# A change to a kernel

A Trainium2 kernel in Tile. Each change is traced through the code before it is run; then its result is given, and at the end why.

## The inputs

From the reference program:

~~~python
D_MODEL = 1024
BATCH = 1
SEQ = 1024
DEPTH = 1
SSM_D_INNER = D_MODEL
SSM_HEAD_DIM = 64
SSM_HEADS = SSM_D_INNER // SSM_HEAD_DIM
SSM_GROUPS = 4
SSM_D_STATE = 128
SSM_CONV = 4
SSM_CHUNK = 128
SSM_CONV_DIM = SSM_D_INNER + 2 * SSM_GROUPS * SSM_D_STATE
SB_HEAD_DIM = 128
SB_HEADS = 4
SB_QBLK = 128
NSA_HEAD_DIM = 64
NSA_Q_HEADS = 8
NSA_KV_HEADS = 2
CMP_STRIDE = 16
CMP_LEN = 2 * CMP_STRIDE
SEL_BLOCK = 64
N_SEL = 8
WINDOW = 512
NSA_QBLK = 32
D_FF = 11 * D_MODEL // 4
FFN_CONV = 3
NORM_EPS = 1e-6
NEG = -1e30
BIG = 1e30
IN_SPLIT_SIZES = (SSM_D_INNER, SSM_CONV_DIM, SSM_HEADS, 3 * SB_HEADS * SB_HEAD_DIM,
                  NSA_Q_HEADS * NSA_HEAD_DIM, 6 * NSA_KV_HEADS * NSA_HEAD_DIM, 3 * NSA_Q_HEADS, 3 * D_MODEL)
D_IN = sum(IN_SPLIT_SIZES)
kernel_name = "hybrid_ssd_stickbreak_nsa_block"
~~~

The reference program's inputs, by name, type and shape:

~~~text
x: float32 [1, 1024, 1024]
pre_mix_norm: float32 [1, 1024]
w_in: float32 [1, 1024, 9000]
ssm_conv_w: float32 [1, 4, 2048]
ssm_conv_b: float32 [1, 2048]
ssm_dt_bias: float32 [1, 16]
ssm_a_log: float32 [1, 16]
ssm_d: float32 [1, 16]
ssm_norm: float32 [1, 1024]
cmp_pos_k: float32 [1, 32, 64]
cmp_w1_k: float32 [1, 2048, 64]
cmp_w2_k: float32 [1, 64, 64]
cmp_pos_v: float32 [1, 32, 64]
cmp_w1_v: float32 [1, 2048, 64]
cmp_w2_v: float32 [1, 64, 64]
w_br_ssm: float32 [1, 1024, 1024]
w_br_sb: float32 [1, 512, 1024]
w_br_nsa: float32 [1, 512, 1024]
w_out: float32 [1, 1024, 1024]
post_mix_norm: float32 [1, 1024]
pre_ffn_norm: float32 [1, 1024]
ffn_w_up: float32 [1, 1024, 5632]
ffn_conv_w: float32 [1, 3, 5632]
ffn_conv_b: float32 [1, 5632]
ffn_w_down: float32 [1, 2816, 1024]
post_ffn_norm: float32 [1, 1024]
~~~

## The kernel

This version passes the check below. Parts that the changes do not touch are left out, as marked.

~~~python
import itertools
from contextlib import ExitStack
import numpy as np
import concourse.bass as bass
import concourse.tile as tile
from concourse import mybir
from concourse._compat import with_exitstack
F32 = mybir.dt.float32
R32 = mybir.dt.float32r
BF = mybir.dt.bfloat16
AF = mybir.ActivationFunctionType
OP = mybir.AluOpType
AX = mybir.AxisListType.X
PSUM = bass.MemoryType.PSUM
DRAM = bass.MemoryType.DRAM
T = 1024
DM = 1024
EPS = 1e-6
NEG = -1e30
# ... lines 20 to 22 left out
PV_PRE, PV_FFN, PV_SSM, PV_D, PV_CW, PV_CB, PV_FW, PV_FB, PV_PM, PV_PF = np.cumsum(
    [0, 8, 8, 8, 8, 64, 16, 132, 44, 8]).tolist()
PV_N = PV_PF + 8
C_ID, C_TI, C_MD, C_ME, C_TS, C_NT, C_NO = [128 * i for i in range(7)]
C_N = 7 * 128
def consts():
# ... lines 29 to 42 left out
    aug = np.zeros((2, 64, T), f)
# ... lines 44 to 64 left out
    add = np.where(valid, np.where(forced, f(1e30), f(0)), f(NEG)).astype(f)
# ... lines 66 to 69 left out
def layout(a):
# ... lines 71 to 92 left out
    wfm = units(w, np.concatenate(cols))
# ... lines 94 to 110 left out
    up = g["ffn_w_up"]
    dn = g["ffn_w_down"]
    dns = [units(dn[c * 128:(c + n) * 128], ar(DM)) for c, n in DOWN]
    out.update(
        xT=np.ascontiguousarray(x.T), wfm=wfm, pv=np.ascontiguousarray(pv),
        hv=np.ascontiguousarray(np.stack([g["ssm_dt_bias"], g["ssm_a_log"]])),
        pos=np.ascontiguousarray(np.tile(np.stack([g["cmp_pos_k"], g["cmp_pos_v"]]).transpose(2, 0, 1), (2, 1, 1))
                                 .reshape(128, 64)),
        w1=np.ascontiguousarray(np.stack([g["cmp_w1_k"], g["cmp_w1_v"]]).reshape(2, 32, 64, 64)
                                .transpose(0, 2, 1, 3)),
        w2=np.ascontiguousarray(np.stack([g["cmp_w2_k"], g["cmp_w2_v"]])),
        wb_ssm=units(g["w_br_ssm"], ar(DM)), wb_sb=units(g["w_br_sb"], ar(DM)),
        wb_nsa=units(g["w_br_nsa"], ar(DM)), wo=units(g["w_out"], ar(DM)),
# ... lines 124 to 141 stand in the diff
    dram = ctx.enter_context(tc.tile_pool(name="scratch", reuse_waits="tile", bufs=1, space=DRAM))
    wp = ctx.enter_context(tc.tile_pool(name="w", reuse_waits="tile", bufs=1))
    TABLE = "natural_log_exp_and_others"
    nc.scalar.preload_act_table_set(TABLE)
    tab = cp.tile([128, C_N], F32, name="tab")
    pv = cp.tile([128, PV_N], F32, name="pv")
    ones = cp.tile([128, 128], F32, name="ones")
    V.memset(ones, 1.0)
    ident = tab[:, C_ID:C_ID + 128]
    tri_i = tab[:, C_TI:C_TI + 128]
    rtab = cp.tile([128, 384], R32, name="rtab")
    tri_s_r, neg_tri_r, neg_one_r = [rtab[:, 128 * i:128 * (i + 1)] for i in range(3)]
    def rsqrt_mean(r, v, ps, n):
        V.tensor_scalar(v, ps, 1.0 / n, EPS, op0=OP.mult, op1=OP.add)
        act(r, v, AF.Ln)
        act(r, r, AF.Exp, scale=-0.5)
        V.tensor_tensor(v, v, r, op=OP.mult)
        V.tensor_tensor(v, v, r, op=OP.mult)
        V.tensor_scalar(v, v, -0.5, 1.5, op0=OP.mult, op1=OP.add)
        V.tensor_tensor(r, r, v, op=OP.mult)
    def sigmoid(dst, src):
        act(dst, src, AF.Exp, scale=-1.0)
        act(dst, dst, AF.Ln, bias=1.0)
        act(dst, dst, AF.Exp, scale=-1.0)
    def pvc(base, i, n=1):
        return pv[:, base + i:base + i + n]
    scr = {}
    def scratch(name, shape):
        scr[name] = dram.tile(shape, F32, name=name, tag=name)
        return scr[name]
    y_d = scratch("y_d", [16 * 128, T])
    g_d = scratch("g_d", [24 * 128, T])
# ... lines 174 to 187 stand in the diff
        out = []
        for h in halves:
            ps = pool.tile([128, 512], F32, name="dense", tag="dense")
            for k in range(nk):
                s = slice(k * 128, (k + 1) * 128)
                for a, b in ((hi, 0), (hi, 1), (lo, 0)):
# ... lines 194 to 199 stand in the diff
        n = len(taps) - 1
        act(o[:, hs(h)], ps, AF.Identity, bias=bias, scale=taps[0])
        if h == 0:
            V.tensor_copy(halo[:, :n], ps[:, 512 - n:])
        for d in range(1, n + 1):
            V.scalar_tensor_tensor(o[:, h * 512 + d:(h + 1) * 512], ps[:, :512 - d], taps[d],
                                   o[:, h * 512 + d:(h + 1) * 512], op0=OP.mult, op1=OP.add)
            if h == 1:
                V.scalar_tensor_tensor(o[:, 512:512 + d], halo[:, n - d:n], taps[d], o[:, 512:512 + d],
                                       op0=OP.mult, op1=OP.add)
# ... lines 210 to 212 left out
    h_lo = hp.tile([128, 8, T], R32, name="h_lo")
    psd = st1.enter_context(tc.tile_pool(name="psd", reuse_waits="tile", bufs=2, space=PSUM))
    psa = st1.enter_context(tc.tile_pool(name="psa", reuse_waits="tile", bufs=1, space=PSUM))
    def h_rhs(k, h):
        s = slice(h * 512, (h + 1) * 512)
        return h_hi[:, k, s], h_lo[:, k, s]
    PS_BUFS = dict(s=2, t=2, o=1, b=1)
    def ps_(tag, dt=F32):
        return psa.tile([128, 512], dt, name="ps_" + tag, tag=tag, bufs=PS_BUFS[tag])
    def ps_s():
        return ps_("s")
    def ps_t():
# ... lines 225 to 232 stand in the diff
    tmw = start.enter_context(tc.tile_pool(name="tm_w", side="right", reuse_waits="tile", bufs=1))
    n1 = ExitStack()
    n1p = n1.enter_context(tc.tile_pool(name="n1", side="right", reuse_waits="tile", bufs=1))
    def load_x(h):
        xs = []
        for k in range(8):
            x = n1p.tile([128, 512], F32, name=f"x{k}", bufs=2)
            nc.sync.dma_start(x, A["xT"][k * 128:(k + 1) * 128, hs(h)])
            xs.append(x)
        return xs
    def norm(h, xs):
        ps = psd.tile([128, 512], F32, name="dense", tag="dense")
        for k in range(8):
            sq = n1p.tile([128, 512], F32, name="sq", bufs=2)
# ... lines 247 to 255 left out
    def load_tm(ci):
        ws = []
        n = 2 * (TM_CHUNKS[ci][1] - TM_CHUNKS[ci][0])
        for p in range(4):
            raw = tmw.tile([128, 592], F32, name="traw", bufs=2)[:, :n]
            nc.sync.dma_start(raw, A[f"wtm{ci}"][p])
            hi = tmw.tile([128, 592], R32, name="thi", bufs=4)[:, :n]
            lo = tmw.tile([128, 592], R32, name="tlo", bufs=4)[:, :n]
# ... lines 264 to 268 left out
    nc.sync.dma_start(pv, A["pv"])
# ... lines 270 to 272 left out
    nc.sync.dma_start(tab, A["c_tab"])
    norm(1, xs[1])
    n1.close()
    V.tensor_copy(rtab, tab[:, C_TS:C_TS + 384])
    U_CMP, U_SB, U_SSM, U_GATE = 0, 2, 14, 38
    def unit_steps(u, evict):
        w = load_w(A["wfm"][u], 1024)
        for h in range(2):
# ... lines 281 to 286 stand in the diff
        def take(self, n):
            for _ in itertools.islice(self.g, n):
                pass
        def rest(self):
# ... lines 291 to 307 stand in the diff
    nsa_stage(nc, tc, nsa, locals(), start)
    nsa.close()
    sb = ExitStack()
    sb_stage(nc, tc, sb, locals())
    sb.close()
    ssd = ExitStack()
# ... lines 314 to 322 left out
def nsa_stage(nc, tc, es, env, start):
    E = L(env)
    A, act, V, P, mm, tr, fl = E.A, E.act, E.V, E.P, E.mm, E.tr, E.fl
    ident, ps_s, ps_t, ps_o, ps_b, ps_tb = E.ident, E.ps_s, E.ps_t, E.ps_o, E.ps_b, E.ps_tb
    kp = es.enter_context(tc.tile_pool(name="nsa_k", reuse_waits="tile", bufs=1))
    qtm = kp.tile([128, 8, 512], F32, name="qtm")
    V1 = kp.tile([128, 8, 2, 2, 65], F32, name="V1")
    sg = kp.tile([128, 8, 24], F32, name="sg")
    KC = [kp.tile([128, 128], F32, name=f"KC{g}") for g in range(2)]
    VC = [kp.tile([128, 128], F32, name=f"VC{g}") for g in range(2)]
# ... lines 333 to 346 left out
    wk = early.enter_context(tc.tile_pool(name="nsa_w", side="right", reuse_waits="tile", bufs=1))
# ... lines 348 to 351 left out
    def token_major(ci, ws):
        n = TM_CHUNKS[ci][1] - TM_CHUNKS[ci][0]
        for t in range(8):
            ps = (ps_s, ps_t)[t % 2]() if ci == 0 else ps_s()
            for k in range(8):
                hi, lo = ws[k // 2]
# ... lines 358 to 375 left out
    for s in range(2):
# ... lines 377 to 388 left out
        def evict(h, ps):
            for b in range(2):
                V.tensor_tensor(kk[b][:, :, h * 32:(h + 1) * 32], ps.rearrange("p (c l) -> p l c", l=16),
                                pos[:, s, b * 16:(b + 1) * 16, None].to_broadcast([128, 16, 32]), op=OP.add)
        for _ in E.unit_steps(E.U_CMP + s, evict):
# ... lines 394 to 401 left out
        pt = ps_b()
# ... lines 403 to 407 left out
        for g in range(2):
            dst = (KC if s == 0 else VC)[g]
# ... lines 410 to 424 left out
    kg = es.enter_context(tc.tile_pool(name="nsa_kg", reuse_waits="tile", bufs=1))
    K1s = [[kg.tile([128, T], R32, name=f"K1_{g}_{a}") for a in range(2)] for g in range(2)]
    K2s = [[kg.tile([128, T], R32, name=f"K2_{g}_{a}") for a in range(2)] for g in range(2)]
# ... lines 428 to 432 left out
    def keys(g):
        K1, K2 = K1s[g], K2s[g]
# ... lines 435 to 453 left out
    nc.sync.dma_start(hv, bass.AP(tensor=A["hv"].tensor, offset=A["hv"].offset, ap=[[0, 128], [16, 2], [1, 16]]))
    dz = wk.tile([128, 8, 16], F32, name="dz")
    V.tensor_tensor(dz, dtr[:, :, 0:16], hv[:, 0:1, :].to_broadcast([128, 8, 16]), op=OP.add)
    da = wk.tile([128, 8, 16], F32, name="da")
    act(da, dz, AF.Abs)
    act(da, da, AF.Exp, scale=-1.0)
    act(da, da, AF.Ln, bias=1.0)
# ... lines 461 to 473 stand in the diff
    start.close()
    wk = es.enter_context(tc.tile_pool(name="nsa_q", reuse_waits="tile", bufs=2))
    def compressed(g, i):
        qs = qtm[:, i, g * 256:(g + 1) * 256]
        pq = ps_b()
        for a in range(2):
# ... lines 480 to 485 stand in the diff
        bias = wk.tile([128, 256], F32, name="cbias")
        nc.sync.dma_start(bias, A["c_bias"][g * 8 + i])
        p = wk.tile([128, 4, 64], F32, name="cp")
        pf = p.rearrange("p h n -> p (h n)")
        V.tensor_tensor(pf, ps, bias, op=OP.add)
        m4 = wk.tile([128, 8], F32, name="m4")
        V.tensor_reduce(m4[:, :4], p, axis=AX, op=OP.max)
        V.tensor_tensor(p, p, m4[:, :4, None].to_broadcast([128, 4, 64]), op=OP.subtract)
        act(pf, pf, AF.Exp)
        V.tensor_reduce(m4[:, 4:8], p, axis=AX, op=OP.add)
        V.reciprocal(m4[:, 4:8], m4[:, 4:8])
        V.tensor_tensor(p, p, m4[:, 4:8, None].to_broadcast([128, 4, 64]), op=OP.mult)
        if i == 0:
            V.tensor_scalar(pf, pf, some, None, op0=OP.mult)
        aug = wk.tile([128, 4, 32], BF, name="aug", bufs=3)
        P.memset(aug, 0.0)
        P.tensor_copy(aug[:, :, 0:3], qa[:, i, g * 4:(g + 1) * 4, :])
        if i >= 4:
            imp = wk.tile([128, 64], F32, name="imp")
            V.tensor_reduce(imp, p.rearrange("p h n -> p n h"), axis=AX, op=OP.add)
            im = wk.tile([128, 16], F32, name="im")
            iv = imp.rearrange("p (b r) -> p b r", r=4)
            V.tensor_reduce(im, iv, axis=AX, op=OP.add)
            V.tensor_tensor(im[:, 0:15], im[:, 0:15], iv[:, 1:16, 0], op=OP.add)
            V.tensor_tensor(im, im, fa[:, i, 0, :], op=OP.mult)
            V.tensor_tensor(im, im, fa[:, i, 1, :], op=OP.add)
            top = wk.tile([128, 8], F32, name="top")
            V.max(top, im)
            left = wk.tile([128, 16], F32, name="left")
# ... lines 515 to 536 stand in the diff
            tr(p1[:, h * 128:(h + 1) * 128], qd[:, h].rearrange("p a d -> p (a d)"), ident)
# ... lines 538 to 553 stand in the diff
                parts = [(lo, hi)] if hi - lo <= 512 else [(lo, lo + (hi - lo) // 256 * 128),
                                                          (lo + (hi - lo) // 256 * 128, hi)]
                for n, (c0, c1) in enumerate(parts):
                    pm = ps_t()
                    w = c1 - c0
                    edge = a == 1 and i >= 4 and c0 == lo
                    last = c1 == hi
                    mm(pm[:, :w], Q1[0:96, h * 128:(h + 1) * 128], K1[a][0:96, c0:c1], start=True,
                       stop=not (edge or last))
                    if edge:
                        mm(pm[:, 0:128], ident_b, mask_e, start=False, stop=not last)
# ... lines 565 to 570 stand in the diff
        MM = wk.tile([128, 4, 32], BF, name="MM")
        P.memset(MM, 0.0)
# ... lines 573 to 594 stand in the diff
                                channel_multiplier=-1)
            elif a == 1 and kb == i - 4:
# ... lines 597 to 660 stand in the diff
    A, act, V, P, mm, tr, fl = E.A, E.act, E.V, E.P, E.mm, E.tr, E.fl
    ident, ps_s, ps_t, ps_o, ps_b = E.ident, E.ps_s, E.ps_t, E.ps_o, E.ps_b
    hd = es.enter_context(tc.tile_pool(name="sb_h", reuse_waits="tile", bufs=2))
    wk = es.enter_context(tc.tile_pool(name="sb_w", reuse_waits="tile", bufs=2))
    def project(h, res):
        q_hi = hd.tile([128, T], R32, name="q_hi")
        q_lo = hd.tile([128, T], R32, name="q_lo")
        k_hi = hd.tile([128, T], R32, name="k_hi")
        k_lo = hd.tile([128, T], R32, name="k_lo")
        v = hd.tile([128, 8, 128], F32, name="v")
        res.extend((q_hi, q_lo, k_hi, k_lo, v))
# ... lines 672 to 679 left out
        def ev_v(c, ps):
            vT = hd.tile([128, 512], F32, name="vT")
            act(vT, ps, AF.Copy)
            pt = E.psd.tile([128, 512], F32, name="dense", tag="dense")
# ... lines 684 to 689 left out
    def chain(h, c, ps_z, ps_out, q_hi, q_lo, k_hi, k_lo, v):
        def tl(nm, dt=F32, bufs=None):
            return wk.tile([128, 512], dt, name=nm, tag=f"{nm}{c}", bufs=bufs)
        po = ps_out()
# ... lines 694 to 696 left out
        for kb in range(top, -1, -1):
            j = kb - 4 * c
            c0 = min(max(j, 0) * 128, 256)
            qs = slice(c * 512 + c0, (c + 1) * 512)
            ks = slice(kb * 128, (kb + 1) * 128)
            dg = slice(c0, (j + 1) * 128)
            def strict(x):
                if j >= 0:
                    P.affine_select(x[:, dg], x[:, dg], pattern=[[1, (j + 1) * 128 - c0]], compare_op=OP.is_ge,
                                    fill=0.0, base=c0 - 128 * j - 1, channel_multiplier=-1)
            pz = ps_z()
# ... lines 708 to 721 left out
            for n, (l, r) in enumerate(terms):
                mm(pz[:, c0:], l, r[:, c0:], start=False, stop=n == len(terms) - 1, skip_group_check=True)
            if kb > 0:
                if kb == top:
                    P.memset(R[:, :c0], 0.0)
                    P.tensor_copy(R[:, c0:], a[:, c0:])
                else:
                    P.tensor_tensor(R[:, c0:], R[:, c0:], a[:, c0:], op=OP.add)
                Rs = (tl("r_hi", R32), tl("r_lo", R32))
                act(Rs[0], R, AF.Copy)
                V.tensor_tensor(Rs[1], R, fl(Rs[0]), op=OP.subtract)
            yield
            act(a[:, c0:], pz[:, c0:], AF.Exp)
# ... lines 735 to 741 stand in the diff
        gens = [chain(h, 1, ps_s, ps_o, *qkv), chain(h, 0, ps_t, ps_b, *qkv)]
        n = m = 0
        while gens:
            for x in list(gens):
                if len(gens) == 2 and x is gens[1] and n % 2:
                    continue
                if next(x, 0) == 0:
                    gens.remove(x)
                m += 1
                if m % SB_FILL == 0:
                    fill.take(1)
            n += 1
    st = [[] for _ in range(4)]
    E.Fill(project(0, st[0])).rest()
    g0, g1 = N_GATES
    cut = [g0 + (g1 - g0) * n // 4 for n in range(5)]
    for h in range(4):
        more = [project(h + 1, st[h + 1])] if h < 3 else []
        fill = E.Fill(*more, E.gates(cut[h], cut[h + 1]))
        attend(h, fill, *st[h])
        fill.rest()
def ssd_stage(nc, tc, es, env):
    E = L(env)
    A, act, V, P, mm, tr, fl = E.A, E.act, E.V, E.P, E.mm, E.tr, E.fl
    ident, ps_s, ps_t, ps_o, ps_b, pvc = E.ident, E.ps_s, E.ps_t, E.ps_o, E.ps_b, E.pvc
# ... lines 767 to 772 stand in the diff
    def project(q, res):
        for u in range(6):
            o = gi.tile([128, T], F32, name=f"ssm{u}")
            res.append(o)
            if u < 4:
                cu = q * 4 + u
                halo = wk.tile([128, 4], F32, name="halo")
            def evict(h, ps):
                x = o[:, E.hs(h)]
                if u < 4:
                    E.conv(o, h, ps, [pvc(PV_CW, 4 * cu + 3 - d) for d in range(4)], pvc(PV_CB, cu), halo)
                tmp = wk.tile([128, 512], F32, name="ssm_t")
                silu(x, x if u < 4 else ps, tmp)
            yield from E.unit_steps(E.U_SSM + 6 * q + u, evict)
    def scan(q, fill, x0, x1, B, C, z0, z1):
# ... lines 788 to 790 left out
        hs = slice(4 * q, 4 * q + 4)
        tb = tri_i[:, None, :].to_broadcast([128, 4, 128])
        def front(c):
# ... lines 794 to 801 left out
            pt = ps_t()
# ... lines 803 to 809 left out
            cb = wk.tile([128, 128], F32, name="cb")
            V.tensor_tensor(cb, pt[:, 384:512], tri_i, op=OP.mult)
            W = wk.tile([128, 4, 128], F32, name="W")
# ... lines 813 to 820 left out
        def back(c, cs, xdt, W, Bt, xe):
# ... lines 822 to 827 left out
            if c < 7:
                pst = pb[:, 256:512]
                mm(pst, Bt, xe.rearrange("p h d -> p (h d)"), start=True, stop=True)
                if c == 0:
                    V.tensor_copy(sf, pst)
                else:
                    V.tensor_tensor(state, state, E.eend[:, c, hs, None].to_broadcast([128, 4, 64]), op=OP.mult)
                    V.tensor_tensor(sf, sf, pst, op=OP.add)
            po = ps_o()
            for h in range(4):
                o = po[(h % 2) * 64:(h % 2 + 1) * 64, (h // 2) * 128:(h // 2 + 1) * 128]
                mm(o, xdt[:, h, :], W[:, h, :], start=h < 2, stop=c == 0, skip_group_check=True)
            if c > 0:
# ... lines 841 to 847 stand in the diff
        st = front(0)
# ... lines 849 to 855 stand in the diff
            act(zs[n], xs[n], AF.Square)
        P.tensor_tensor(z0, z0, z1, op=OP.add)
        for h in range(2):
            s = slice(h * 512, (h + 1) * 512)
            ps = ps_s()
            mm(ps, E.ones, z0[:, s], start=True, stop=True)
            E.rsqrt_mean(z1[:, s], z0[:, s], ps, 256)
        for n in range(2):
            V.scalar_tensor_tensor(xs[n], xs[n], pvc(PV_SSM, 2 * q + n), z1, op0=OP.mult, op1=OP.mult)
            r0 = (2 * q + n) * 128
            nc.sync.dma_start(E.y_d[r0:r0 + 128, :], xs[n])
# ... lines 867 to 878 stand in the diff
    load_w, fm_unit = E.load_w, E.fm_unit
# ... lines 880 to 887 stand in the diff
    hs = E.hs
    br = ExitStack()
    yp = br.enter_context(tc.tile_pool(name="y", reuse_waits="tile", bufs=9))
    bt = br.enter_context(tc.tile_pool(name="br", reuse_waits="tile", bufs=2))
    def load_y(k):
        raw = bt.tile([128, T], F32, name="yraw")
        nc.sync.dma_start(raw, E.y_d[k * 128:(k + 1) * 128, :])
        hi = yp.tile([128, T], R32, name="yhi")
        lo = yp.tile([128, T], R32, name="ylo")
        act(hi, raw, AF.Copy)
        V.tensor_tensor(lo, raw, fl(hi), op=OP.subtract)
        return hi, lo
    part = {}
    for n, (br_i, k0, nk, src) in enumerate(((2, 12, 4, "wb_nsa"), (1, 8, 4, "wb_sb"), (0, 0, 8, "wb_ssm"))):
        ys = [load_y(k0 + k) for k in range(nk)]
        for j in range(8):
            pss = fm_unit(psd, load_w(A[src][j], nk * 128), lambda k, h: [y[:, hs(h)] for y in ys[k]], nk)
            e = bt.tile([128, T], F32, name="ge")
            nc.sync.dma_start(e, E.g_d[(br_i * 8 + j) * 128:(br_i * 8 + j + 1) * 128, :])
            for h in range(2):
# ... lines 908 to 914 left out
                elif n == 2:
                    P.tensor_tensor(b, part[h, j], b, op=OP.add)
                    hi, lo = mix[h, j] = hi_t(), lo_t()
                    act(hi, b, AF.Copy)
                    V.tensor_tensor(lo, b, fl(hi), op=OP.subtract)
    br.close()
    op = ExitStack()
    ow = op.enter_context(tc.tile_pool(name="ow", reuse_waits="tile", bufs=2))
    for h in range(2):
        o = ow.tile([128, 8, 512], F32, name="o")
        ss = ow.tile([128, 512], F32, name="oss")
        def sumsq(j, src):
            if j == 0:
                act(ss, src, AF.Square)
# ... lines 929 to 935 stand in the diff
            r = ow.tile([128, 512], F32, name="orstd")
            E.rsqrt_mean(r, ss, ps, DM)
            return r
        for j in range(8):
            ps, = fm_unit(psd, load_w(A["wo"][j], 1024), lambda k, _: mix[h, k], 8, halves=(h,))
            act(o[:, j, :], ps, AF.Copy)
# ... lines 942 to 1000 stand in the diff
            for k in range(nf):
                for n, (a, b) in enumerate(((hi, 0), (hi, 1), (lo, 0))):
                    mm(ps[:, :W], a[:, k * 128:(k + 1) * 128], ms[k][b][:, s], start=k == 0 and n == 0,
# ... lines 1004 to 1024 stand in the diff
    arrays = layout(inputs)
    arrays.update(consts())
    nc = bacc.Bacc("TRN2", target_bir_lowering=False, num_devices=1)
    A = {k: nc.dram_tensor("in_" + k, v.shape, mybir.dt.from_np(v.dtype), kind="ExternalInput").ap()
         for k, v in arrays.items()}
    outT = nc.dram_tensor("out_0_dram", (DM, T), F32, kind="ExternalOutput").ap()
    with tile.TileContext(nc) as tc:
        trunk(tc, A, outT)
    r = run_bass_kernel_spmd(nc, [{"in_" + k: v for k, v in arrays.items()}], core_ids=[0])
    return np.ascontiguousarray(r.results[0]["out_0_dram"].T)[None]
~~~

## The check

Each version is built for the chip and then run in the instruction-level simulator with its race detector on. The run must end, and the outputs must be finite and agree with the reference within bounds. A version can fail by a data race, a semaphore race, a deadlock, NaN or inf, wrong values, a read of memory that it has not written, or a refusal by the build. The simulator fills memory that was never written with NaN and refuses most reads of bytes that still belong to an earlier tile. Tile gives a tile its slot at its first write; tiles of one tag take their slots in the order in which the code first writes them, while other ready work may be reordered; a deadlock over slots is found when the kernel is built.

## Change 1, to the kernel above

~~~diff
--- before.py
+++ after.py
@@ -124,18 +124,28 @@
         wup=units(up, fch), **{f"wdn{i}": d for i, d in enumerate(dns)})
     return out
 TM_CHUNKS = [(0, 256), (256, 512), (512, 768), (768, 1064)]
-DOWN = [(0, 4), (4, 4), (8, 4), (12, 4), (16, 4), (20, 2)]
-N_GATES = (12, 17)
-NSA_FILL = (2, 2, 2, 2, 2, 1, 1, 0)
+DOWN = [(0, 4), (4, 4), (8, 4), (12, 4), (16, 2), (18, 4)]
+LAST = [(0, 512), (512, 768), (768, 1024)]
+N_GATES = (9, 14)
+NSA_FILL = (2, 0)
+NSA_SLOTS = 9
+NSA_LAG = 2
 SB_FILL = 3
 SSD_FILL = 2
+SSD_LAST = 4
+SSD_GATES = 4
 @with_exitstack
 def trunk(ctx: ExitStack, tc: tile.TileContext, A: dict, outT: bass.AP, dbg=None):
     nc = tc.nc
     act = nc.scalar.activation
     V, P = nc.vector, nc.gpsimd
-    mm = nc.tensor.matmul
-    tr = nc.tensor.transpose
+    in_order = [False]
+    def pe(f):
+        def g(*a, **k):
+            i = f(*a, **k)
+            return tc.keep_in_program_order(i) if in_order[0] else i
+        return g
+    mm, tr = pe(nc.tensor.matmul), pe(nc.tensor.transpose)
     def fl(ap):
         return ap.bitcast(F32)
     cp = ctx.enter_context(tc.tile_pool(name="const", reuse_waits="tile", bufs=1))
@@ -174,14 +184,12 @@
     x1_d = scratch("x1_d", [DM, T])
     if dbg is not None:
         dbg.update(scr)
-    def load_w(src, n, bufs=2, pool=None, raws=2):
-        pool = pool or wp
-        raw = pool.tile([128, n], F32, name="wraw", bufs=raws)
+    def load_w(src, n, tiles=None):
+        raw = wp.tile([128, n], F32, name="wraw", bufs=2)
         nc.sync.dma_start(raw, src)
-        hi = pool.tile([128, n], R32, name="whi", bufs=bufs)
-        lo = pool.tile([128, n], R32, name="wlo", bufs=bufs)
+        hi, lo = tiles or (wp.tile([128, n], R32, name="whi", bufs=2), wp.tile([128, n], R32, name="wlo", bufs=2))
         act(hi, raw, AF.Copy)
-        P.tensor_tensor(lo, raw, fl(hi), op=OP.subtract)
+        (V if tiles else P).tensor_tensor(lo, raw, fl(hi), op=OP.subtract)
         return hi, lo
     def fm_unit(pool, w, rhs, nk, halves=(0, 1)):
         hi, lo = w
@@ -194,6 +202,15 @@
                     mm(ps, a[:, s], rhs(k, h)[b], start=k == 0 and a is hi and b == 0, stop=k == nk - 1 and a is lo)
             out.append(ps)
         return out
+    def half_unit(pool, w, rhs, nk, h, out):
+        ps = pool.tile([128, 512], F32, name="dense", tag="dense")
+        out.append(ps)
+        hi, lo = w
+        for k in range(nk):
+            s = slice(k * 128, (k + 1) * 128)
+            for a, b in ((hi, 0), (hi, 1), (lo, 0)):
+                mm(ps, a[:, s], rhs(k, h)[b], start=k == 0 and a is hi and b == 0, stop=k == nk - 1 and a is lo)
+            yield
     def hs(h):
         return slice(h * 512, (h + 1) * 512)
     def conv(o, h, ps, taps, bias, halo):
@@ -225,8 +242,8 @@
         return ps_("t")
     def ps_o():
         return ps_("o")
-    def ps_b():
-        return ps_("b")
+    def ps_b(dt=F32):
+        return ps_("b", dt)
     def ps_tb():
         return ps_("t", BF)
     start = ExitStack()
@@ -281,6 +298,12 @@
             ps, = fm_unit(psd, w, h_rhs, 8, halves=(h,))
             evict(h, ps)
             yield
+    def fine_steps(u, evict):
+        w = load_w(A["wfm"][u], 1024)
+        for h in range(2):
+            out = []
+            yield from half_unit(psd, w, h_rhs, 8, h, out)
+            evict(h, out[0])
     class Fill:
         def __init__(self, *gens):
             self.g = itertools.chain(*gens)
@@ -291,17 +314,18 @@
             for _ in self.g:
                 pass
     gp = st1.enter_context(tc.tile_pool(name="gp", reuse_waits="tile", bufs=2))
-    def gates(j0, j1):
+    def gates(j0, j1, steps=unit_steps):
         for j in range(j0, j1):
             def evict(h, ps):
                 e = gp.tile([128, 512], F32, name="gate_e")
                 sigmoid(e, ps)
                 nc.sync.dma_start(g_d[j * 128:(j + 1) * 128, hs(h)], e)
-            yield from unit_steps(U_GATE + j, evict)
+            yield from steps(U_GATE + j, evict)
     keep = st1.enter_context(tc.tile_pool(name="keep", reuse_waits="tile", bufs=1))
     dt_t = keep.tile([128, 8, 16], F32, name="dt_t")
     dta_hi = keep.tile([128, 8, 16], R32, name="dta_hi")
     dta_lo = keep.tile([128, 8, 16], R32, name="dta_lo")
+    dta = keep.tile([128, 8, 16], F32, name="dta")
     eac = keep.tile([128, 8, 16], F32, name="eac")
     eend = keep.tile([128, 8, 16], F32, name="eend")
     nsa = ExitStack()
@@ -461,13 +485,8 @@
     V.scalar_tensor_tensor(E.dt_t, dz, 0.0, da, op0=OP.max, op1=OP.add)
     ea = wk.tile([128, 16], F32, name="ea")
     act(ea, hv[:, 1, :], AF.Exp)
-    dta = wk.tile([128, 8, 16], F32, name="dta")
+    dta = E.dta
     V.scalar_tensor_tensor(dta, E.dt_t, -1.0, ea[:, None, :].to_broadcast([128, 8, 16]), op0=OP.mult, op1=OP.mult)
-    df = dta.rearrange("p c h -> p (c h)")
-    for lhs, dst in ((E.tri_i, E.eac), (E.ones, E.eend)):
-        ps = ps_b()
-        mm(ps[:, :128], lhs, df, start=True, stop=True)
-        act(dst.rearrange("p c h -> p (c h)"), ps[:, :128], AF.Exp)
     V.tensor_copy(E.dta_hi, dta)
     V.tensor_tensor(E.dta_lo, dta, fl(E.dta_hi), op=OP.subtract)
     early.close()
@@ -480,6 +499,7 @@
             tr(pq[:, a * 128:(a + 1) * 128], qs[:, a * 128:(a + 1) * 128], ident)
         qT = wk.tile([128, 2, 128], F32, name="qT", bufs=1)
         act(qT.rearrange("p a b -> p (a b)"), pq[:, :256], AF.Copy)
+        yield
         ps = pq[:, 256:]
         for a in range(2):
             mm(ps[:, a * 128:(a + 1) * 128], qT[:, a, :], KC[g], start=True, stop=True)
@@ -515,22 +535,24 @@
             V.match_replace(left, in_to_replace=top, in_values=im, imm_value=-3e38)
             V.tensor_tensor(left, left, im, op=OP.is_equal)
             V.tensor_scalar(aug[:, :, 3:19], left[:, None, :].to_broadcast([128, 4, 16]), NEG, None, op0=OP.mult)
+        for _ in range(3):
+            yield
         pt = ps_b()
         for a in range(2):
             tr(pt[:, a * 128:(a + 1) * 128], pf[:, a * 128:(a + 1) * 128], ident)
         pT = wk.tile([128, 2, 128], F32, name="pT", bufs=1)
         act(pT.rearrange("p a b -> p (a b)"), pt[:, :256], AF.Copy)
+        yield
         po = pt[:, 256:]
         for a in range(2):
             mm(po[:, a * 128:(a + 1) * 128], pT[:, a, :], VC[g], start=True, stop=True)
         y = wk.tile([128, 4, 64], F32, name="yacc", bufs=4)
         V.tensor_tensor(y, po.rearrange("p (h d) -> p h d", h=4),
                         sg[:, i, g * 4:(g + 1) * 4, None].to_broadcast([128, 4, 64]), op=OP.mult)
-        return g, i, qs, aug, y
-    def operands(g, i, qs, aug, y):
+        yield
         Q1 = wk.tile([128, 512], R32, name="Q1", bufs=3)
         Q2 = wk.tile([128, 512], R32, name="Q2", bufs=3)
-        p1 = ps_t()
+        p1 = ps_b()
         qd = wk.tile([128, 4, 2, 64], F32, name="qd", tag="qd", bufs=1)
         V.tensor_copy(qd, qs.rearrange("p (h d) -> p h d", h=4)[:, :, None, :].to_broadcast([128, 4, 2, 64]))
         for h in range(4):
@@ -538,16 +560,20 @@
         act(Q2, p1, AF.Copy)
         act(Q1[0:64, :], p1[0:64], AF.Copy)
         V.tensor_tensor(Q2[64:128, :], p1[64:128], fl(Q2[64:128, :]), op=OP.subtract)
-        p2 = ps_tb()
+        yield
+        yield
+        p2 = ps_b(BF)
         for h in range(4):
             tr(p2[64:96, h * 128:(h + 1) * 128], aug[:, h, :], ident_b)
         V.tensor_copy(Q1[64:96, :], p2[64:96])
-        return g, i, Q1, Q2, y
-    def maxima(g, i, Q1, Q2, y):
+        res[g, i] = Q1, Q2, y
+    def maxima(g, i):
         K1 = K1s[g]
+        Q1 = res[g, i][0]
         k0s = (0, max(0, i - 4))
         mx = wk.tile([128, 4, 2, 2], F32, name="mx")
         P.memset(mx, -3e38)
+        count = 0
         for h in range(4):
             for a in range(2):
                 lo, hi = k0s[a] * 128, (i + 1) * 128
@@ -565,6 +591,9 @@
                     if last:
                         mm(pm[:, w - 128:w], ident_b, mask_d, start=False, stop=True)
                     V.tensor_reduce(mx[:, h, a, n:n + 1], pm[:, :w], axis=AX, op=OP.max)
+                    count += 1
+                    if count % 2 == 0:
+                        yield
         m = wk.tile([128, 4, 2], F32, name="m")
         V.tensor_reduce(m, mx, axis=AX, op=OP.max)
         V.tensor_scalar(m, m, -1.0, None, op0=OP.mult)
@@ -573,22 +602,20 @@
         mv = MM[:, :, 0:4].rearrange("p h (a s) -> p h a s", a=2)
         V.tensor_copy(mv[:, :, :, 0], m)
         V.tensor_tensor(mv[:, :, :, 1], m, mv[:, :, :, 0], op=OP.subtract)
+        yield
         p3 = ps_tb()
         for h in range(4):
             tr(p3[96:128, h * 128:(h + 1) * 128], MM[:, h, :], ident_b)
         V.tensor_copy(Q1[96:128, :], p3[96:128])
-        return g, i, Q1, Q2, y
-    anchor = [None]
-    def attend(g, i, Q1, Q2, y):
-        K1, K2 = K1s[g], K2s[g]
-        k0s = (0, max(0, i - 4))
-        todo = []
-        def score(a, kb):
+    def attend():
+        run = []
+        def score(g, i, a, kb):
+            Q1, Q2, _ = res[g, i]
             pz = ps_s()
             ks = slice(kb * 128, (kb + 1) * 128)
-            anchor[0] = mm(pz, K1[a][:, ks], Q1, start=True, stop=False)
-            mm(pz, K2[a][:, ks], Q2, start=False, stop=True)
-            w = wk.tile([128, 4, 128], F32, name="wT", bufs=3)
+            mm(pz, K1s[g][a][:, ks], Q1, start=True, stop=False)
+            mm(pz, K2s[g][a][:, ks], Q2, start=False, stop=True)
+            w = wk.tile([128, 4, 128], F32, name="wT", bufs=4)
             act(w.rearrange("p h q -> p (h q)"), pz, AF.Exp)
             if kb == i:
                 P.affine_select(w, w, pattern=[[0, 4], [1, 128]], compare_op=OP.is_ge, fill=0.0, base=0,
@@ -597,64 +624,80 @@
                 P.affine_select(w, w, pattern=[[0, 4], [-1, 128]], compare_op=OP.is_ge, fill=0.0, base=-1,
                                 channel_multiplier=1)
             return w
-        def value(a, kb, w):
-            if kb == k0s[a]:
-                po[a] = ps_o()
-            mm(po[a][:65], V1[:, kb, a, g, :], w.rearrange("p h q -> p (h q)"), start=(kb == k0s[a]),
-               stop=(kb == i))
+        def value(w, g, i, a, kb):
+            k0 = max(0, i - 4) if a else 0
+            if kb == k0:
+                po[0] = ps_o()
+            mm(po[0][:65], V1[:, kb, a, g, :], w.rearrange("p h q -> p (h q)"), start=(kb == k0), stop=(kb == i))
             if kb == i:
-                oT[a] = wk.tile([128, 512], F32, name="oT", bufs=2)
-                act(oT[a][:65], po[a][:65], AF.Copy)
-        def merge(a):
+                oT = wk.tile([128, 512], F32, name="oT", bufs=2)
+                act(oT[:65], po[0][:65], AF.Copy)
+                later.append((1, lambda: merge(oT, g, i, a)))
+        def merge(oT, g, i, a):
+            y = res[g, i][2]
             pb = ps_s()
             pbv = pb[:, :4 * 66].rearrange("p (h d) -> p h d", h=4)
             for h in range(4):
-                tr(pbv[:, h, 0:65], oT[a][:65, h * 128:(h + 1) * 128], ident[:65, :65])
+                tr(pbv[:, h, 0:65], oT[:65, h * 128:(h + 1) * 128], ident[:65, :65])
             f = wk.tile([128, 4], F32, name="of")
             V.reciprocal(f, pbv[:, :, 64])
             V.tensor_tensor(f, f, sg[:, i, (a + 1) * 8 + g * 4:(a + 1) * 8 + (g + 1) * 4], op=OP.mult)
             o = wk.tile([128, 4, 64], F32, name="ob")
             V.tensor_tensor(o, pbv[:, :, 0:64], f[:, :, None].to_broadcast([128, 4, 64]), op=OP.mult)
             V.tensor_tensor(y, y, o, op=OP.add)
-        po, oT = {}, {}
-        blocks = [(a, kb) for a in range(2) for kb in range(k0s[a], i + 1)]
-        n0 = i + 1
-        ws = []
-        for n, (a, kb) in enumerate(blocks):
-            ws.append(score(a, kb))
-            if n >= 1:
-                value(*blocks[n - 1], ws[n - 1])
-            if n == n0 + min(1, i):
-                merge(0)
-        value(*blocks[-1], ws[-1])
-        return g, i, y, lambda: merge(1)
-    def finish(g, i, y, merge):
-        merge()
-        pt = ps_s()
-        yf = y.rearrange("p h d -> p (h d)")
-        for a in range(2):
-            tr(pt[:, a * 128:(a + 1) * 128], yf[:, a * 128:(a + 1) * 128], ident)
-        yT = wk.tile([128, 2, 128], F32, name="yT", bufs=1)
-        act(yT.rearrange("p a b -> p (a b)"), pt[:, :256], AF.Copy)
-        r0 = (12 + 2 * g) * 128
-        nc.sync.dma_start(E.y_d[r0:r0 + 256, i * 128:(i + 1) * 128].rearrange("(a p) q -> p a q", p=128), yT)
+            if a == 1:
+                later.append((2, lambda: finish(g, i, y)))
+        def finish(g, i, y):
+            pt = ps_s()
+            yf = y.rearrange("p h d -> p (h d)")
+            for a in range(2):
+                tr(pt[:, a * 128:(a + 1) * 128], yf[:, a * 128:(a + 1) * 128], ident)
+            yT = wk.tile([128, 2, 128], F32, name="yT", bufs=1)
+            act(yT.rearrange("p a b -> p (a b)"), pt[:, :256], AF.Copy)
+            r0 = (12 + 2 * g) * 128
+            nc.sync.dma_start(E.y_d[r0:r0 + 256, i * 128:(i + 1) * 128].rearrange("(a p) q -> p a q", p=128), yT)
+        po, later, wait = [None], [], []
+        while True:
+            b = yield
+            now = [f for n, f in later if n == 0]
+            later[:] = [(n - 1, f) for n, f in later if n > 0]
+            wait.append(b and (score(*b), *b))
+            for f in now:
+                f()
+            b = yield
+            if len(wait) > NSA_LAG:
+                b = wait.pop(0)
+                if b:
+                    value(*b)
     order = [(g, i) for g in range(2) for i in range(8)]
-    fill = E.Fill(E.gates(0, N_GATES[0]))
-    ca, cb, cm = [], [], []
-    for n in range(-3, 16):
-        if n + 3 < 16:
-            ca.append(compressed(*order[n + 3]))
-        if 0 <= n + 2 < 16:
-            cb.append(operands(*ca.pop(0)))
-        if 0 <= n + 1 < 16:
-            cm.append(maxima(*cb.pop(0)))
-            if n == -1:
-                fill.take(4)
-        if n >= 0:
+    res = {}
+    fill = E.Fill(E.gates(0, N_GATES[0], E.fine_steps))
+    E.in_order[0] = True
+    att = attend()
+    next(att)
+    for n in range(-2, 17):
+        ga = compressed(*order[n + 2]) if 0 <= n + 2 < 16 else iter(())
+        gb = maxima(*order[n + 1]) if 0 <= n + 1 < 16 else iter(())
+        blocks = []
+        if 0 <= n < 16:
             g, i = order[n]
-            finish(*attend(*cm.pop(0)))
-            with tc.issue_after(anchor[0].ins):
-                fill.take(NSA_FILL[i])
+            blocks = [(g, i, a, kb) for a in range(2) for kb in range(max(0, i - 4) if a else 0, i + 1)]
+        slots = max(NSA_SLOTS, len(blocks)) if n < 16 else 6
+        blocks = [None] * (slots - len(blocks)) + blocks
+        for b in blocks:
+            att.send(b)
+            idle = next(ga, 0) == 0
+            idle = next(gb, 0) == 0 and idle
+            fill.take(NSA_FILL[0] if b is None else NSA_FILL[1] + idle)
+            next(att)
+        for _ in itertools.chain(ga, gb):
+            pass
+    df = E.dta.rearrange("p c h -> p (c h)")
+    for lhs, dst in ((E.tri_i, E.eac), (E.ones, E.eend)):
+        ps = ps_b()
+        mm(ps[:, :128], lhs, df, start=True, stop=True)
+        act(dst.rearrange("p c h -> p (c h)"), ps[:, :128], AF.Exp)
+    E.in_order[0] = False
     fill.rest()
 def sb_stage(nc, tc, es, env):
     E = L(env)
@@ -735,7 +778,7 @@
             strict(a)
             mm(po[:, c0:], v[:, kb, :], a[:, c0:], start=kb == top, stop=kb == 0, skip_group_check=True)
             yield
-        y = wk.tile([128, 512], F32, name="ysb", bufs=1)
+        y = wk.tile([128, 512], F32, name="ysb", bufs=2)
         act(y, po, AF.Copy)
         nc.sync.dma_start(E.y_d[(8 + h) * 128:(9 + h) * 128, c * 512:(c + 1) * 512], y)
     def attend(h, fill, *qkv):
@@ -767,6 +810,7 @@
     gi = es.enter_context(tc.tile_pool(name="ssd_g", reuse_waits="tile", bufs=2))
     wk = es.enter_context(tc.tile_pool(name="ssd_w", reuse_waits="tile", bufs=2))
     tri_i = E.tri_i
+    last = [None]
     def silu(dst, src, tmp):
         E.sigmoid(tmp, src)
         V.tensor_tensor(dst, src, tmp, op=OP.mult)
@@ -841,7 +885,7 @@
                 yf = yi.rearrange("p h d -> p (h d)")
                 for n in range(2):
                     ns = slice(n * 128, (n + 1) * 128)
-                    mm(po[:, ns], yf[:, ns], ident, start=False, stop=True, skip_group_check=True)
+                    last[0] = mm(po[:, ns], yf[:, ns], ident, start=False, stop=True, skip_group_check=True)
             for n in range(2):
                 V.scalar_tensor_tensor(xs[n][:, cs], xs[n][:, cs], pvc(PV_D, 2 * q + n), po[:, n * 128:(n + 1) * 128],
                                        op0=OP.mult, op1=OP.add)
@@ -849,7 +893,7 @@
         for c in range(8):
             new = front(c + 1) if c < 7 else None
             back(*st)
-            fill.take(SSD_FILL)
+            fill.take(SSD_FILL if q < 3 else c < SSD_LAST)
             st = new
         for n in range(2):
             V.tensor_tensor(xs[n], xs[n], zs[n], op=OP.mult)
@@ -867,12 +911,13 @@
     st = [[] for _ in range(4)]
     E.Fill(project(0, st[0])).rest()
     g1 = N_GATES[1]
-    cut = [g1 + (24 - g1) * n // 4 for n in range(5)]
+    cut = [g1 + (24 - SSD_GATES - g1) * n // 3 for n in range(4)] + [24]
     for q in range(4):
         more = [project(q + 1, st[q + 1])] if q < 3 else []
         fill = E.Fill(*more, E.gates(cut[q], cut[q + 1]))
         scan(q, fill, *st[q])
-        fill.rest()
+        with tc.issue_after(last[0].ins):
+            fill.rest()
 def tail_stage(nc, tc, es, env):
     E = L(env)
     A, act, V, P, mm, tr, fl, pvc = E.A, E.act, E.V, E.P, E.mm, E.tr, E.fl, E.pvc
@@ -880,8 +925,8 @@
     psd = es.enter_context(tc.tile_pool(name="psd2", reuse_waits="tile", bufs=6, space=PSUM))
     psn = es.enter_context(tc.tile_pool(name="psn", reuse_waits="tile", bufs=2, space=PSUM))
     mp = es.enter_context(tc.tile_pool(name="mixed", reuse_waits="tile", bufs=1))
-    def hi_t():
-        return mp.tile([128, 512], R32, name="hi", bufs=16)
+    def hi_t(dt=R32):
+        return mp.tile([128, 512], dt, name="hi", bufs=16)
     def lo_t(dt=R32):
         return mp.tile([128, 512], dt, name="lo", bufs=17)
     mix, h2 = {}, {}
@@ -929,7 +974,7 @@
             else:
                 sq = ow.tile([128, 512], F32, name="osq")
                 act(sq, src, AF.Square)
-                P.tensor_tensor(ss, ss, sq, op=OP.add)
+                V.tensor_tensor(ss, ss, sq, op=OP.add)
         def rstd():
             ps = psn.tile([128, 512], F32, name="psn", tag="psn")
             mm(ps, E.ones, ss, start=True, stop=True)
@@ -942,59 +987,103 @@
             sumsq(j, ps)
         r = rstd()
         for j in range(8):
-            x = ow.tile([128, 512], F32, name="ox")
+            x = ow.tile([128, 512], F32, name="ox", bufs=8)
             nc.sync.dma_start(x, A["xT"][j * 128:(j + 1) * 128, hs(h)])
             V.scalar_tensor_tensor(o[:, j, :], o[:, j, :], pvc(PV_PM, j), r, op0=OP.mult, op1=OP.mult)
             V.tensor_tensor(o[:, j, :], o[:, j, :], x, op=OP.add)
             sumsq(j, o[:, j, :])
             nc.sync.dma_start(E.x1_d[j * 128:(j + 1) * 128, hs(h)], o[:, j, :])
         r = rstd()
-        for j in range(8):
-            V.scalar_tensor_tensor(o[:, j, :], o[:, j, :], pvc(PV_FFN, j), r, op0=OP.mult, op1=OP.mult)
-            hi, lo = h2[h, j] = hi_t(), lo_t()
-            act(hi, o[:, j, :], AF.Copy)
-            V.tensor_tensor(lo, o[:, j, :], fl(hi), op=OP.subtract)
+        for j in range(9):
+            if j < 8:
+                i = V.scalar_tensor_tensor(o[:, j, :], o[:, j, :], pvc(PV_FFN, j), r, op0=OP.mult, op1=OP.mult)
+                tc.keep_in_program_order(i)
+                hi, lo = h2[h, j] = hi_t(), lo_t()
+                act(hi, o[:, j, :], AF.Copy)
+            if j > 0:
+                hi, lo = h2[h, j - 1]
+                if j % 2:
+                    P.tensor_tensor(lo, o[:, j - 1, :], fl(hi), op=OP.subtract)
+                else:
+                    tc.keep_in_program_order(V.tensor_tensor(lo, o[:, j - 1, :], fl(hi), op=OP.subtract))
     op.close()
     fw = es.enter_context(tc.tile_pool(name="ffn", reuse_waits="tile", bufs=1))
     acc = fw.tile([128, 8, T], F32, name="acc")
     def h2_rhs(k, h):
         return h2[h, k]
-    def up(f, s):
-        u = 2 * f + s
-        pss = fm_unit(psd, load_w(A["wup"][u], 1024), h2_rhs, 8)
-        o = fw.tile([128, T], F32, name=f"u{s}", bufs=2 - s)
-        halo = fw.tile([128, 4], F32, name="halo", bufs=2)
-        for h, ps in enumerate(pss):
-            E.conv(o, h, ps, [pvc(PV_FW, 3 * u + 2 - d) for d in range(3)], pvc(PV_FB, u), halo)
-        return o
+    def up_tiles():
+        return [(fw.tile([128, T], F32, name=f"u{s}", bufs=2), fw.tile([128, 4], F32, name="halo", bufs=4))
+                for s in range(2)]
+    def up(f, tiles, halves=(0, 1)):
+        for s, (o, halo) in enumerate(tiles):
+            u = 2 * f + s
+            w = load_w(A["wup"][u], 1024)
+            for h in halves:
+                ps, = fm_unit(psd, w, h2_rhs, 8, halves=(h,))
+                E.conv(o, h, ps, [pvc(PV_FW, 3 * u + 2 - d) for d in range(3)], pvc(PV_FB, u), halo)
+            if s == 0 and halves[-1] == 1:
+                act(o, o, AF.Gelu_apprx_tanh)
+        if halves[-1] == 0:
+            return
+        a, b = tiles[0][0], tiles[1][0]
+        V.tensor_tensor(a, a, b, op=OP.mult)
+        hi = fw.tile([128, T], R32, name="mhi", bufs=6)
+        lo = fw.tile([128, T], R32, name="mlo", bufs=6)
+        act(hi, a, AF.Copy)
+        V.tensor_tensor(lo, a, fl(hi), op=OP.subtract)
+        ms.append((hi, lo))
+    def down(ci, ms, also=None):
+        nf = DOWN[ci][1]
+        for j in range(8):
+            pss = fm_unit(psd, load_w(A[f"wdn{ci}"][j], nf * 128), lambda k, h: [m[:, hs(h)] for m in ms[k]], nf)
+            for h, ps in enumerate(pss):
+                if ci == 0:
+                    act(acc[:, j, hs(h)], ps, AF.Copy)
+                else:
+                    V.tensor_tensor(acc[:, j, hs(h)], acc[:, j, hs(h)], ps, op=OP.add)
+            if also:
+                also(j)
+    todo = None
+    last = len(DOWN) - 1
+    first = [up_tiles() for _ in range(2)]
+    for f, tiles in enumerate(first):
+        up(f, tiles, (0,))
     for ci, (f0, nf) in enumerate(DOWN):
         ms = []
         for f in range(f0, f0 + nf):
-            a = up(f, 0)
-            act(a, a, AF.Gelu_apprx_tanh)
-            b = up(f, 1)
-            V.tensor_tensor(a, a, b, op=OP.mult)
-            hi = fw.tile([128, T], R32, name="mhi", bufs=5)
-            lo = fw.tile([128, T], R32, name="mlo", bufs=5)
-            act(hi, a, AF.Copy)
-            V.tensor_tensor(lo, a, fl(hi), op=OP.subtract)
-            ms.append((hi, lo))
-        last = ci == len(DOWN) - 1
+            if f < len(first):
+                up(f, first[f], (1,))
+            else:
+                up(f, up_tiles())
+        if ci < last - 1:
+            down(ci, ms)
+        elif ci < last:
+            todo = ms
+    tc.keep_in_program_order(nc.scalar.preload_act_table_set(E.TABLE))
+    ws, x1s = [], []
+    down(last - 1, todo, lambda j: ws.append(load_w(A[f"wdn{last}"][j], 512, (hi_t(), lo_t()))))
+    for j in range(8):
+        x1s.append((hi_t(F32), lo_t(F32)))
+        for h in range(2):
+            nc.sync.dma_start(x1s[j][h], E.x1_d[j * 128:(j + 1) * 128, hs(h)])
+    nf = DOWN[last][1]
+    ended = None
+    def start_norm(s, ss):
+        W = s.stop - s.start
+        ps = psn.tile([128, 512], F32, name="psn", tag="psn")
+        mm(ps[:, :W], E.ones, ss[:, :W], start=True, stop=True)
+        r = fw.tile([128, T], F32, name="u1", bufs=2)
+        E.rsqrt_mean(r[:, :W], ss[:, :W], ps[:, :W], DM)
         for j in range(8):
-            if not last:
-                pss = fm_unit(psd, load_w(A[f"wdn{ci}"][j], nf * 128), lambda k, h: [m[:, hs(h)] for m in ms[k]], nf)
-                for h, ps in enumerate(pss):
-                    if ci == 0:
-                        act(acc[:, j, hs(h)], ps, AF.Copy)
-                    else:
-                        V.tensor_tensor(acc[:, j, hs(h)], acc[:, j, hs(h)], ps, op=OP.add)
-    tc.keep_in_program_order(nc.scalar.preload_act_table_set(E.TABLE))
-    NP = 4
-    W = T // NP
-    ws = [load_w(A[f"wdn{ci}"][j], nf * 128, bufs=8, pool=fw) for j in range(8)]
-    for q in range(NP):
-        s = slice(q * W, (q + 1) * W)
-        ss = fw.tile([128, W], F32, name="fss", bufs=2)
+            V.tensor_tensor(acc[:, j, s], acc[:, j, s], r[:, :W], op=OP.mult)
+            h = s.start // 512
+            x1 = x1s[j][h][:, s.start - h * 512:s.stop - h * 512]
+            (V if s.stop == T and j % 2 else P).tensor_tensor(x1, x1, acc[:, j, s], op=OP.add)
+            nc.sync.dma_start(E.outT[j * 128:(j + 1) * 128, s], x1)
+    for s0, s1 in LAST:
+        s = slice(s0, s1)
+        W = s1 - s0
+        ss = fw.tile([128, T], F32, name="u0", bufs=2)
         for j in range(8):
             ps = psd.tile([128, 512], F32, name="dense", tag="dense")
             hi, lo = ws[j]
@@ -1004,21 +1093,17 @@
                        stop=k == nf - 1 and n == 2)
             V.tensor_tensor(acc[:, j, s], acc[:, j, s], ps[:, :W], op=OP.add)
             if j == 0:
-                act(ss, acc[:, j, s], AF.Square)
+                act(ss[:, :W], acc[:, j, s], AF.Square)
             else:
-                sq = fw.tile([128, W], F32, name="fsq", bufs=2)
-                act(sq, acc[:, j, s], AF.Square)
-                P.tensor_tensor(ss, ss, sq, op=OP.add)
-        ps = psn.tile([128, 512], F32, name="psn", tag="psn")
-        mm(ps[:, :W], E.ones, ss, start=True, stop=True)
-        r = fw.tile([128, W], F32, name="frstd", bufs=2)
-        E.rsqrt_mean(r, ss, ps[:, :W], DM)
-        for j in range(8):
-            V.scalar_tensor_tensor(acc[:, j, s], acc[:, j, s], pvc(PV_PF, j), r, op0=OP.mult, op1=OP.mult)
-            x1 = fw.tile([128, W], F32, name="fx1", bufs=2)
-            nc.sync.dma_start(x1, E.x1_d[j * 128:(j + 1) * 128, s])
-            V.tensor_tensor(x1, x1, acc[:, j, s], op=OP.add)
-            nc.sync.dma_start(E.outT[j * 128:(j + 1) * 128, s], x1)
+                sq = fw.tile([128, 512], F32, name="fsq", bufs=2)
+                act(sq[:, :W], acc[:, j, s], AF.Square)
+                V.tensor_tensor(ss[:, :W], ss[:, :W], sq[:, :W], op=OP.add)
+            act(acc[:, j, s], acc[:, j, s], AF.Copy, scale=pvc(PV_PF, j))
+            if j == 3 and ended:
+                start_norm(*ended)
+                ended = None
+        ended = s, ss
+    start_norm(*ended)
 def kernel(**inputs):
     import concourse.bacc as bacc
     from concourse.bass_utils import run_bass_kernel_spmd
~~~

### Trace

**1. The diff in order.**
- Constants: `DOWN` ends `(16, 2), (18, 4)`; `LAST` has three column ranges; `N_GATES`, the fill counts, `NSA_SLOTS = 9` and `NSA_LAG = 2` are set.
- `mm` and `tr` are wrapped by `pe`, with the flag `in_order`.
- `load_w` takes ready tiles; `half_unit` and `fine_steps` use psd tag `dense`.
- `ps_b(dt)`; `dta` moves to pool `keep`.
- NSA: `compressed`, `maxima` and `attend` become generators; `operands` is merged into the first; tags b, t, s, o and wT, Q1, oT, yacc are touched; the eac/eend matmuls move to the end of the stage.
- SB: `ysb` gets two slots. SSD: `last[0]`, `issue_after`, new fill cuts.
- Tail: `hi_t(dt)`, `ox` bufs 8, split `up`, postponed `down`, and a final norm over u0, u1 and the hi/lo slots.

**2. `half_unit`.** Does the sliced fill break a group? `start` holds only at k=0, hi, b=0, and `stop` only at k=7, lo. The group keeps its own `dense` tile, so matmuls placed between its slices go to other banks. The Trainium skill's PSUM page confines a first matmul's clearing to its own 2 KiB bank and the quadrants it writes. The partial sum survives.

**3. Tag b (one slot) in `compressed`.** Uses in order: `pq` (read into qT, then scores, read by the bias add); `pt` (pT, then `po`, read into y); `p1` (read by two `act` copies and one V subtract); `p2` (copied to Q1[64:96]). Each tile's last read is written before the next `ps_b()`. Only one `compressed` is alive, and the leftover is exhausted by `chain(ga, gb)` before the next n. No cycle arises on tag b.

**4. Q1, Q2, yacc.** With three Q1 slots, iteration n writes order n+2 over order n-1. Every score of n-1 is written in iteration n-1, since `send(b)` calls `score` at once. y has four slots: n+2 displaces n-2, whose finish falls early in iteration n-1. Both counts hold.

**5. wT and oT.** At slot s, `wait` holds s-2, s-1 and s, so three wT tiles are live of four. For i=0 the two values come in adjacent slots, giving two oT tiles, and the two slots hold them. `po[0]` is replaced only after `act(oT[:65], ...)` is written.

**6. Maxima.** `res[g, i][0]` for order n+1 was set in iteration n-1, and for order 0 in n=-2. i=7 has 4 parts per head, so 16 reductions, 8 yields and one more; any rest is drained by the chain. Tag t (two slots) is read by its reduce straight away.

**7. Fill counts.** `NSA_FILL[1] + idle` is 0 or 1, and `c < SSD_LAST` is a bool usable by `islice`. The cuts are 14, 16, 18, 20, 24, so all 24 gates are covered: 9 in NSA, 9 to 14 in SB, the rest in SSD.

**8. The delay line of `attend`.** Do the last block's followers all run? Let order 15 (g=1, i=7) score its last block, a=1 and kb=7, in slot S, the last of n=15. The pop needs `len(wait) > NSA_LAG`, that is 3 entries. Two entries stay after each pop, so slot S is popped in the second half of S+2. There `kb == i`, and `later.append((1, ...merge))` runs.
- S+3: the entry has n=1, so it is not taken and becomes 0.
- S+4: `now` holds merge. It runs after `later` was decremented and appends `(2, finish)`.
- S+5: 2 becomes 1.
- S+6: 1 becomes 0.
- S+7: finish would run.

**9. How many slots follow S?** `range(-2, 17)` ends at n=16, where `slots = ... else 6` gives six `None` blocks, S+1 to S+6. Each does one `send` and one `next`, which is exactly one trip of the `while True`. Nothing advances `att` afterwards: the eac/eend matmuls and `fill.rest()` follow. At S+6 `now` is computed before the decrement, so the zero left then is never acted on. The last `finish` is therefore never emitted. For a middle order the next iteration has at least nine slots, so its finish does run; only order 15 loses it.

**10. Who else writes those bytes?** finish has `r0 = (12 + 2 * g) * 128 = 1792` and stores rows 1792 to 2047, columns 896 to 1023 of `y_d`. SB writes rows from 8·128 up to 12·128; SSD writes rows 0 to 1023; the other NSA finishes write other columns or g=0 rows. No printed line writes this block. `y_d` is a scratch tile with its own tag and no initial fill in print.

**11. Who reads them?** In the tail, `load_y(k)` with `k0 + k` = 14 and 15 does `nc.sync.dma_start(raw, E.y_d[k * 128:(k + 1) * 128, :])`, the full 1024 columns. It reads the 128 unwritten columns on every schedule. The filler is NaN.

**12. Moved dta.** `E.dta` sits in `keep` and is written in NSA before `early.close()`. eac and eend are still written before SSD starts. This is in order.

**13. Tail slots.** mhi/mlo: `todo` holds 2 and the last chunk 4, which equals six. halo: f=0 and f=1 hold four. `hi`: 8 weights and 8 x1 tiles make sixteen after h2 is done. u0 for the third `LAST` range reuses the first's, whose norm was written during the second range.

**14. Tail space.** acc 32 KiB, u 16, mhi/mlo 48, fsq 4, hi/lo 66, w 24 and constants about 7 come to some 197 KiB before the small halo tiles, against about 208. No refusal can be shown. A `Copy` with a per-partition scale is allowed for by the Trainium skill's activation-table page, which has scale pointers work the same whichever table is read.

**15. Weighing.** One fault is certain: six drain slots where seven are needed with lag 2 and the further delays of 1 and 2. Nothing found earlier stops the build or the run. The forecast is a read by `load_y` of `y_d` bytes that no instruction wrote. NaN in the outputs would be the same fault seen later.

Verdict before the run: it reads memory that it has not written, or goes out of bounds (chance of passing: 4 in 100).

### Result

The version produced NaN or inf.

~~~text
NonfiniteError: y_d_69 has 16384 nan elements, 12.5%
~~~

## Trying a fix

Step 9 of the trace found this fault. The 16384 elements of `y_d_69` are 128 rows times the 128 columns of order 15, and 12.5% is 128 of 1024 columns. The drain must supply a seventh slot, so that its `send` runs the last `finish`.

~~~diff
--- before.py
+++ after.py
@@ -683,5 +683,5 @@
             g, i = order[n]
             blocks = [(g, i, a, kb) for a in range(2) for kb in range(max(0, i - 4) if a else 0, i + 1)]
-        slots = max(NSA_SLOTS, len(blocks)) if n < 16 else 6
+        slots = max(NSA_SLOTS, len(blocks)) if n < 16 else NSA_LAG + 5
         blocks = [None] * (slots - len(blocks)) + blocks
         for b in blocks:
~~~

`NSA_LAG + 5` is 7, so `finish` for order 15 runs at S+7 and both 128-row blocks get columns 896 to 1023. The seventh slot adds one tag s tile, one `yT` and up to two fill steps; it adds no space. `yT` has one slot, whose earlier store is free to end first. What remains open is the tail, whose values the NaN kept from being checked; its slot counts and scaling hold on reading. Chance of passing: 88 in 100.

The patched version passed the check.

The run confirms the seventh slot: the build accepts it, and the outputs, the tail's values included, are finite and within bounds. It does not show behaviour on a chip, where the patched version was not run. The patch cures the fault, since the missing store is now emitted. It gives up no part of the change and adds no ordering beyond that slot's own work. No other printed place has the same slip.

## Why change 1 failed

The deciding rule is code arithmetic: a drain must outlast the lag and both queued delays, and `now` is taken before the counts fall, so each queued follow-up costs one slot more than its number. Before the change, `finish(*attend(*cm.pop(0)))` called the last step directly in every round, so nothing was left to drain.

A chip would be harmed: the failing version never stores that block, so the branch matmul would use whatever DRAM held (not run).

The trace in hindsight. Steps 8 to 11 decided it, and the patched version, which differs only in the drain count, bears them out. The verdict named a read of memory never written. The check reported that fault as NaN in `y_d`, because the simulator fills such memory with NaN, and its count fits one of the two 128-row blocks that the missing store covers. Step 4's "early" is loose: that finish falls in the seventh of nine to thirteen slots, still before iteration n reuses the slot, so its count holds. Step 14's total left out unprinted extras and so could only say that no refusal was shown; both builds settled that the tiles fit. The pass also agrees with the tail's slot counts in step 13.

To carry over. When direct calls become a software pipeline with a lag and queued follow-ups, count the drain trips needed by the last item through every delay, including whether the queue is read before or after its counts fall, and check that its final store is emitted.
